# A change to a kernel

A Trainium2 kernel in Tile. Each change is traced through the code before it is run; then its result is given, and at the end why.

## The inputs

From the reference program:

~~~python
D_MODEL = 1024
BATCH = 1
SEQ = 256
DEPTH = 1
GRID_W = 64
CTX_LEN = 256
N_MOD = 6
NORM_EPS = 1e-6
MIX_WIDTH = D_MODEL
RET_HEADS = 4
RET_WIDTH = MIX_WIDTH // 2
RET_DV = RET_WIDTH // RET_HEADS
RET_DK = RET_DV // 2
RET_CHUNK = 128
DIFF_HEADS = 4
DIFF_WIDTH = MIX_WIDTH - RET_WIDTH
DIFF_DV = DIFF_WIDTH // DIFF_HEADS
DIFF_D = DIFF_DV // 2
Q_BLOCK = 128
ROPE_DIM = RET_DK
ROPE_BASE = 10000.0
RET_QK_COLS = RET_HEADS * RET_DK
IN_SPLITS = (RET_QK_COLS, 2 * RET_QK_COLS, 2 * RET_QK_COLS + RET_WIDTH, 2 * RET_QK_COLS + 2 * RET_WIDTH, 2 * RET_QK_COLS + 2 * RET_WIDTH + DIFF_WIDTH, 2 * RET_QK_COLS + 2 * RET_WIDTH + 2 * DIFF_WIDTH)
IN_COLS = 2 * RET_QK_COLS + 2 * RET_WIDTH + 3 * DIFF_WIDTH
PEER_HEADS = 8
PEER_NKEYS = 128
PEER_N_EXPERTS = PEER_NKEYS * PEER_NKEYS
PEER_QDIM = 256
PEER_HALF = PEER_QDIM // 2
PEER_TOPK = 16
PEER_BLOCK = 128
DEPTH_2 = 2
N_A = DEPTH_2 // 2
N_B = DEPTH_2 - N_A
CONV_W = 3
N_HEADS = 8
HEAD_DIM = D_MODEL // N_HEADS
def setup_inputs(seed=0):
    out = dict(first_inputs(seed))
    for name, value in second_inputs(seed + 1).items():
        if name != "x":
            out[name + "_2"] = value
    return out
def setup_inputs(seed=0):
    import zlib
    import numpy as np
    out = dict(_drawn_inputs(seed))
    spreads = {}
    factors = {'norm1_g': 5.726,
     'norm2_g': 8.0,
     'ret_norm_g': 8.0,
     'diff_qk_norm_g': 8.0,
     'diff_lambda': 4.098,
     'diff_norm_g': 8.0,
     'norm_mem_2': 8.0,
     'norm_memkv_2': 8.0,
     'norm_ffn_2': 3.593,
     'norm_final_2': 2.81,
     'kv_norm_2': 8.0}
    for name, (base, spread) in spreads.items():
        noise = np.random.default_rng([zlib.crc32(name.encode()), seed]).standard_normal(out[name].shape)
        drawn = base * np.exp(spread * noise) if base else spread * noise
        out[name] = __import__('jax').numpy.asarray(drawn.astype(out[name].dtype))
    for name, factor in factors.items():
        out[name] = (out[name] * factor).astype(out[name].dtype)
    return out
~~~

## The kernel

This version passes the check below. Parts that the changes do not touch are left out, as marked.

~~~python
from contextlib import ExitStack
import numpy as np
import concourse.bass as bass
import concourse.tile as tile
from concourse import mybir
F32 = mybir.dt.float32
F32R = mybir.dt.float32r
I32 = mybir.dt.int32
U32 = mybir.dt.uint32
AF = mybir.ActivationFunctionType
OP = mybir.AluOpType
AX = mybir.AxisListType
PSUM = bass.MemoryType.PSUM
DRAM = bass.MemoryType.DRAM
P = 128
T = 256
D = 1024
KC = 8
EPS = 1e-6
NCH = 128
NKC_FF = 22
LAM_INIT = 0.8 - 0.6
BANKS = {"mm": 3, "sc": 2, "aux": 2, "pair": 2, "fill": 1}
RATE = 1.5
DECAY = (2, 15, 10, 'h', ('g', 0))
SOON = 1
PLACE_K = 4
RAW2 = 3
MRAW = 4
# ... lines 30 to 40 stand in the diff
POS = 40
MEMK = 4
NORM1 = 0
BYP = 2
CADD = 'vector'
MIXLO = 'v'
RETLO = 'v'
AHEAD = 1
MID = 1
# ... lines 50 to 56 stand in the diff
    def __init__(self, ctx, tc, io):
        self.ctx, self.tc, self.nc, self.io = ctx, tc, tc.nc, io
        self.const = ctx.enter_context(tc.tile_pool(name="const", bufs=1))
        self.wpool = ctx.enter_context(tc.tile_pool(name="weights", bufs=2))
        self.psfill = ctx.enter_context(tc.tile_pool(name="psfill", bufs=1, space=PSUM))
        self.lo_turn = 0
        self.folding = []
        self.filler = self.steady = iter(())
        self.rate, self.due = RATE, 0
        self.adder = self.nc.gpsimd
        self.lo_plan = "v"
    def pool(self, ctx, name, bufs=1, **kw):
        return ctx.enter_context(self.tc.tile_pool(name=name, bufs=bufs, **kw))
    def banks(self, ctx, name):
        self.ps = ctx.enter_context(self.tc.tile_pool(name="psum" + name, bufs=2, space=PSUM))
    def psum(self, shape, tag="mm"):
        pool = self.psfill if tag == "fill" else self.ps
        return pool.tile(shape, F32, name=tag, tag=tag, bufs=BANKS[tag])
    def after(self, ins, other):
        self.tc.add_manual_dep(ins.ins, other.ins.name,
                               mybir.DependencyInfo(mybir.DependencyClass.NoSync, mybir.DependencyReason.DATA),
                               reason="order")
    def raw(self, src, pool=None, tag="raw", bufs=3):
        t = (pool or self.wpool).tile([P, 1024], F32, name=tag, tag=tag, bufs=bufs)
        self.nc.sync.dma_start(t, src)
        return t
    def split_w(self, raw, pool, pre, plan=None):
        nc = self.nc
        w = raw.shape[1]
        hi = pool.tile([P, w], F32R, name=pre + "hi", tag=pre + "hi", bufs=3)
        lo = pool.tile([P, w], F32R, name=pre + "lo", tag=pre + "lo", bufs=2 if pre == "w" else 3)
        self.hi_copy = nc.scalar.copy(hi, raw)
        if plan is None:
            plan = self.lo_plan[self.lo_turn % len(self.lo_plan)]
            self.lo_turn += 1
        (nc.vector if plan == "v" else nc.gpsimd).tensor_sub(lo, raw, hi)
        return hi, lo
    def weight(self, src, lo=None):
        if lo is None:
            self.due += self.rate
            while self.due >= 1:
                next(self.steady, None)
                self.due -= 1
        return self.split_w(self.raw(src), self.wpool, "w", lo)
    def mm3(self, out, pairs, first=True, last=True, late=False):
        nc = self.nc
        n = len(pairs)
        order = [(s, i) for s in range(3) for i in range(n)]
        if late:
            order.sort(key=lambda si: (si[1], si[0]))
        for j, (s, i) in enumerate(order):
            wh, wl, xh, xl = pairs[i]
            a, b = ((wh, xh), (wl, xh), (wh, xl))[s]
            self.matmul = nc.tensor.matmul(out, a, b, start=first and j == 0, stop=last and j == 3 * n - 1)
    def fill(self, n):
        for _ in range(n):
            next(self.filler, None)
    def at(self, place):
        self.fill(PLACES.get(place, 0))
        for _ in range(DECAY.count(place)):
            next(self.decaying)
    def block(self, out, src, x, cols=slice(None), lo=None, late=False, w=None):
        wh, wl = w or self.weight(src, lo)
        self.mm3(out, [(wh[:, k * P:(k + 1) * P], wl[:, k * P:(k + 1) * P],
                        x[0][:, k, cols], x[1][:, k, cols]) for k in range(KC)], late=late)
    def natural(self, tag, srcs, toks, done, lo=None):
        for _ in self.natural_steps(tag, srcs, toks, done, lo):
            pass
    def natural_steps(self, tag, srcs, toks, done, lo=None):
        nc = self.nc
        for n in range(len(srcs) // 2):
            outs = [self.psum([P, 2, T], tag) for _ in range(len(toks) // 2)]
            for q in range(2):
                wh, wl = self.weight(srcs[2 * n + q], lo)
                for i, (xh, xl) in enumerate(toks):
                    for kk in range(4):
                        k = 4 * q + kk
                        w = slice(kk * T, kk * T + T)
                        for s, (a, b) in enumerate(((xh, wh), (xl, wh), (xh, wl))):
                            self.matmul = nc.tensor.matmul(outs[i // 2][:, i % 2], a[:, k, :], b[:, w],
# ... lines 137 to 141 left out
                yield
# ... lines 143 to 177 left out
    def tracked_norm(self, pool, tag, bank="aux", urgent=False, last=None, **kw):
        last = not urgent if last is None else last
        s = self.psum([P, T], bank)
# ... lines 181 to 193 left out
    def modulated(self, pool, tags, x, r, A, Bv, h, cols):
        nc = self.nc
        for k in range(KC):
            t = pool.tile([P, T], F32, name="modt", tag=tags[k % len(tags)], bufs=2)
            nc.vector.scalar_tensor_tensor(t, x[:, k], A[:, k:k + 1], r, op0=OP.mult, op1=OP.mult)
# ... lines 199 to 215 left out
    def constants(self):
        nc, io, c = self.nc, self.io, self.const
        self.ident = c.tile([P, P], F32, name="ident")
        self.iota = c.tile([P, P], F32, name="iota")
# ... lines 220 to 228 left out
    def load_constants(self):
        nc, io = self.nc, self.io
        for t, name in ((self.ident, "ident"), (self.bmod, "b_mod"), (self.iota, "iota")):
# ... lines 232 to 240 left out
    def mod_group(self, pool, g):
# ... lines 242 to 259 left out
        def turn():
# ... lines 261 to 263 left out
            nc.vector.tensor_tensor(self.mod[:, 4 * g:4 * g + 4, :], tr,
                                    self.bmod[:, 4 * g:4 * g + 4, None].to_broadcast([P, 4, 2]), op=OP.add)
# ... lines 266 to 269 left out
    def mod_rest(self, pool, groups):
# ... lines 271 to 278 left out
        for g, half in ((g, half) for g in groups for half in range(2)):
            acc = pool.tile([P, 512], F32, name="macc", tag="macc", bufs=2)
            for k in range(KC):
# ... lines 282 to 290 left out
                yield
            c0 = 16 + 8 * g + 4 * half
            late.append((acc, slice(c0, c0 + 4)))
        for _ in range(4):
            yield
# ... lines 296 to 308 left out
    def decay(self, pool, M):
# ... lines 310 to 312 left out
        nc.sync.dma_start(d, io["decay"][None, :].to_broadcast([P, 8]))
# ... lines 314 to 332 left out
        yield
        for h in range(4):
# ... lines 335 to 343 left out
            yield
    def lam(self, pool, ls):
        nc, io = self.nc, self.io
        lp = self.load(pool, "lam", [P, 4, 64], src=io["lam"][None].to_broadcast([P, 4, 64]))
# ... lines 348 to 354 left out
    def mixer(self):
        nc, io, tc = self.nc, self.io, self.tc
        with ExitStack() as ctx:
# ... lines 358 to 364 left out
            with ExitStack() as c1:
                p1 = self.pool(c1, "mix1")
                ctxT = p1.tile([P, KC, T], F32, name="ctxT")
                self.filler = self.mem_ahead(fpool, p1)
# ... lines 369 to 371 left out
                self.mod_start(p1)
                self.at("s")
                self.lam(p1, ls)
                self.decaying = self.decay(p1, M)
                for g in range(4):
                    self.mod_group(p1, g)
# ... lines 378 to 384 left out
                r1 = self.norm(p1, self.x, "nr", bufs=2)
                r2 = self.norm(p1, ctxT, "nr", bufs=2)
# ... lines 387 to 389 left out
                bx = p1.tile([P, KC, 2], F32, name="bx")
                nc.vector.tensor_copy(bx, self.mod[:, 0:8, :])
                self.modulated(p1, ("modt",), self.x, r1, ax, bx[:, :, 0], h, X)
# ... lines 393 to 395 left out
                gates = [self.psum([P, 2, T]) for _ in range(2)]
# ... lines 397 to 400 left out
                self.modulated(p1, ("modt",), ctxT, r2, ac, bx[:, :, 1], h, C)
# ... lines 402 to 405 left out
                for _ in self.decaying:
# ... lines 407 to 440 left out
            def turned(z, kq):
                for (q, _), out in zip(z, kq):
                    self.rope_out(pool, q[:, :T], out[:, :T], cos, sin)
                return kq
            def weigh(hd, kq):
                dk, dq = kq
                es = []
                for tt in range(2):
                    e, rs = [], pool.tile([P, 6], F32, name="dsm", tag="dsm", bufs=3)
                    for p in range(2):
                        s = self.psum([P, 2 * T], "sc")
                        nc.tensor.matmul(s, dq[p * 64:p * 64 + 64, tt * P:(tt + 1) * P],
# ... lines 453 to 462 left out
            def apply(hd, es):
                aT = pool.tile([P, 4, 2, P], F32, name="aT", tag="aT", bufs=1)
                for tt, e in enumerate(es):
# ... lines 466 to 468 left out
                    nc.scalar.copy(aT[:, :, tt], tr)
# ... lines 470 to 492 left out
            rk = [pool.tile([P, 2 * T], F32, name="rk", tag="dk", bufs=2) for _ in range(2)]
            rq = [pool.tile([P, T], F32, name="rq", tag="dq", bufs=2) for _ in range(2)]
# ... lines 495 to 538 left out
            for _ in self.steady:
# ... lines 540 to 542 left out
            self.fill(20)
# ... lines 544 to 551 left out
                nc.vector.scalar_tensor_tensor(self.x[:, m], o, gate[:, m:m + 1], self.x[:, m],
                                               op0=OP.mult, op1=OP.add)
                self.track(self.x[:, m], m, ("hdy", "hna"))
                self.at(("o", m))
    def head_squared(self, pool, y):
        nc = self.nc
        ys = pool.tile([P, T], F32, name="hdy", tag="hdy", bufs=2)
        sq = pool.tile([P, T], F32, name="hna", tag="hna", bufs=2)
        nc.scalar.activation(sq, y, AF.Square)
        nc.vector.tensor_copy(ys, y)
        return ys, sq
    def head_norm(self, pool, y, g, out=None):
        nc = self.nc
        ys, sq = y
        s = self.psum([P, T], "aux")
        nc.tensor.matmul(s, self.ones, sq, start=True, stop=True)
        r = self.rstd(pool, s, P, "hn", a=sq, bufs=2)
        if out is None:
            out = ys
        nc.vector.scalar_tensor_tensor(out, ys, g, r, op0=OP.mult, op1=OP.mult)
        return out
    def squared(self, pool, o, n):
        nc = self.nc
        w = n * T
        q = pool.tile([P, w], F32, name=f"qkq{n}", tag=f"qkq{n}", bufs=2)
        sq = pool.tile([P, w], F32, name=f"qkr{n}a", tag=f"qkr{n}a", bufs=1)
        nc.scalar.copy(q, o)
        nc.scalar.activation(sq, q, AF.Square)
        return q, sq
    def qk_norm(self, pool, z, bd, g, out, n):
        nc = self.nc
        q, sq = z
        w = n * T
        s = self.psum([P, w], "aux")
        nc.tensor.matmul(s, bd, sq, start=True, stop=True)
        r = self.rstd(pool, s, 64, f"qkr{n}", (P, w), a=sq)
        if n == 2:
            nc.vector.scalar_tensor_tensor(out[:, T:], q[:, T:], g, r[:, T:], op0=OP.mult, op1=OP.mult)
        nc.vector.scalar_tensor_tensor(q[:, :T], q[:, :T], g, r[:, :T], op0=OP.mult, op1=OP.mult)
    def peer(self):
        nc, io = self.nc, self.io
        with ExitStack() as ctx:
            self.banks(ctx, "peer")
            big = self.pool(ctx, "slots")
            pool = self.pool(ctx, "peer")
            slots = big.tile([P, NCH, T], F32, name="slots")
            h = (pool.tile([P, KC, T], F32R, name="h2h"), pool.tile([P, KC, T], F32R, name="h2l"))
            space = slots[:, FREE:, :].rearrange("p c t -> p (c t)")
            at = [0]
            def take(n):
                a = space[:, at[0]:at[0] + n]
                at[0] += n
                assert at[0] <= (NCH - FREE) * T
                return a
            gctx = ExitStack()
            gpool = self.pool(gctx, "gates")
            a2 = self.scale_of(4, G_NORM2, 0, 2)
            self.modulated(gpool, ("gel", "glo"), self.x, self.r0, a2, self.mod[:, 24:32, 0], h, slice(None))
            keys = take(2048).rearrange("p (a n) -> p a n", a=16)
            nc.sync.dma_start(keys, io["keys"])
            sel = [take(3 * P).rearrange("p (a n) -> p a n", a=3) for _ in range(2)]
            selT = gpool.tile([P, 2, T], F32, name="selT")
            gate_hi, gate_ratio = gpool.tile([P, T], F32, name="gatehi"), self.r0
            qs = [take(T) for _ in range(4)]
            S = [take(4 * P).rearrange("p (a n) -> p a n", a=4) for _ in range(8)]
            def query(j):
                o = self.psum([P, T])
                self.block(o, io["w_query"][j], h)
                q = qs[j % 4]
                nc.scalar.copy(q, o)
                return q
            sps = []
            def scores(j, q):
                if j % 4 == 0:
                    sps[:] = [self.psum([P, 2, 4, P], "pair")]
                for tt in range(2):
                    nc.tensor.matmul(sps[0][:, tt, j % 4], q[:, tt * P:(tt + 1) * P], keys[:, j],
                                     start=True, stop=True)
                if j % 4 == 3:
                    for tt in range(2):
# ... lines 632 to 643 stand in the diff
                z = sets[tt]
                Sx = S[2 * hp + tt]
                v = z["v"].rearrange("p (a n) -> p a n", a=4)
                iu = z["iu"].rearrange("p (a n) -> p a n", a=4)
                w = z["w"].rearrange("p (a n) -> p a n", a=4)
                for i in range(4):
                    nc.vector.max(v[:, i, 0:8], Sx[:, i])
                    nc.vector.max_index(iu[:, i, 0:8], v[:, i, 0:8], Sx[:, i])
                    nc.vector.match_replace(w[:, i], v[:, i, 0:8], Sx[:, i], LOWEST)
# ... lines 653 to 668 stand in the diff
                    nc.vector.max_index(pu[:, i, 0:8], best[:, i, 0:8], cf[:, i])
                    nc.vector.match_replace(w2[:, i], best[:, i, 0:8], cf[:, i], LOWEST)
# ... lines 671 to 684 stand in the diff
                    nc.vector.tensor_tensor(one, one, ii[:, :, side, None, :].to_broadcast([P, 2, 16, 16]),
                                            op=OP.mult)
# ... lines 687 to 694 stand in the diff
                    e = sel[tt][:, 2].rearrange("p (h n) -> p h n", h=8)
                    top = b[:, :, 0:1].to_broadcast([P, 8, 16])
                    nc.vector.tensor_tensor(e, b, top, op=OP.subtract)
                    ex = nc.scalar.activation(e, e, AF.Exp)
                    self.after(ex, behind)
                    behind = ex
                for tt in range(2):
                    st = stats[tt]
                    e = sel[tt][:, 2].rearrange("p (h n) -> p h n", h=8)
                    nc.vector.tensor_reduce(st[:, 0:8], e, axis=AX.X, op=OP.add)
                    nc.vector.reciprocal(st[:, 8:16], st[:, 0:8])
                    nc.vector.tensor_tensor(e, e, st[:, 8:16, None].to_broadcast([P, 8, 16]), op=OP.mult)
            def turn():
                for tt in range(2):
                    cols = slice(tt * P, (tt + 1) * P)
                    tr = self.psum([P, 3, P], "pair")
                    for i in range(3):
                        nc.tensor.transpose(tr[:, i], sel[tt][:, i], self.ident)
                    nc.scalar.copy(selT[:, :, cols], tr[:, 0:2])
                    hi, ratio = gate_hi[:, cols], gate_ratio[:, cols]
                    nc.scalar.copy(hi.bitcast(F32R), tr[:, 2])
                    low, inv = stats[tt][:, 0:P], stats[tt][:, P:]
                    nc.vector.tensor_sub(low, tr[:, 2], hi)
                    nc.vector.tensor_scalar(inv, hi, 1e-36, None, op0=OP.max)
                    nc.vector.reciprocal(inv, inv)
                    nc.vector.tensor_mul(ratio, low, inv)
            def routing():
# ... lines 722 to 727 stand in the diff
                q = ahead
# ... lines 729 to 744 stand in the diff
                    yield A, Bt
            def group(g, done):
                ts = slice(g * TG, g * TG + TG)
                o = self.psum([P, TG, 2, P], "pair")
                for j in range(2):
                    while len(ready) < AHEAD and (part := next(parts, None)):
                        ready.append(part)
                    A, Bt = ready.pop(0)
                    for i in range(2):
                        nc.tensor.matmul(o[:, 2 * j + i], A[:, i], Bt[:, i], start=True, stop=True)
                lo = gpool.tile([P, TG, P], F32, name="glo", tag="glo", bufs=2)
                nc.scalar.copy(lo, o[:, :, 1])
                if done:
                    nc.vector.tensor_add(lo[:, :, :done], o[:, :, 0, :done], lo[:, :, :done])
                    sl = slots[:, :done, ts].rearrange("p c t -> p t c")
                    getattr(nc, GMUL).tensor_mul(sl, lo[:, :, :done], sl)
# ... lines 761 to 771 stand in the diff
                if half >= 2 * R1 - 1:
                    want = min(NG, -(-NG * (half - 2 * R1 + 2) // (NCH - 2 - 2 * R1)))
                    while gdone < want:
                        group(gdone, done)
                        gdone += 1
            for cp in range(NCH // 2):
                self.lo_plan = UPLAN if cp < R1 else GPLAN
                o = self.psum([P, 2, T])
                for i in range(2):
                    self.block(o[:, i], io["peer_u"][2 * cp + i], h)
                    if i == 0 and MID:
                        groups(2 * cp - 1, 2 * cp)
                if cp == NCH // 2 - 1:
                    first = self.weight(io["peer_v"][0])
                tau = gdone * TG
                sl = slots[:, 2 * cp:2 * cp + 2, :]
                if tau < T:
                    gelu = nc.scalar.activation(sl[:, :, tau:], o[:, :, tau:], AF.Gelu)
# ... lines 790 to 796 stand in the diff
                if cp == RT:
                    turn()
                groups(2 * cp, 2 * cp + 2)
            self.lo_plan = "v"
            gctx.close()
            pool = self.pool(ctx, "experts")
            acc = [self.psum([P, 2, 512], "pair") for _ in range(2)]
            if "mod_dbg" not in io:
                self.steady, self.rate = self.mod_rest(pool, (3,)), 1
            def chunk(c):
                w = self.weight(io["peer_v"][c]) if c else first
                a = pool.tile([P, T], F32R, name="acth", tag="acth", bufs=2)
                b = pool.tile([P, T], F32R, name="actl", tag="actl", bufs=2)
                nc.scalar.copy(a, slots[:, c])
                nc.vector.tensor_sub(b, slots[:, c], a)
                return a, b, w
            def product(c, th, a, b, w):
                tsl = slice(th * P, th * P + P)
                for s, (x, wt) in enumerate(((a, w[0]), (b, w[0]), (a, w[1]))):
                    for dh in range(2):
                        nc.tensor.matmul(acc[th][:, dh], x[:, tsl], wt[:, dh * 512:dh * 512 + 512],
                                         start=c == 0 and s == 0, stop=c == NCH - 1 and s == 2)
            def collect(th):
                tsl = slice(th * P, th * P + P)
                for q in range(4):
                    e = nc.scalar.copy if th or q % 2 else nc.vector.tensor_copy
                    e(ot[:, th, q * T:(q + 1) * T], acc[th][:, q // 2, q % 2 * T:q % 2 * T + T])
                for q in range(2):
                    tr = self.psum([P, 4, P])
                    for i in range(4):
                        k = 4 * q + i
                        nc.tensor.transpose(tr[:, i], ot[:, th, k * P:(k + 1) * P], self.ident)
                    for i in range(4):
                        k = 4 * q + i
                        nc.vector.scalar_tensor_tensor(self.x[:, k, tsl], tr[:, i], gate[:, k:k + 1],
                                                       self.x[:, k, tsl], op0=OP.mult, op1=OP.add)
            gate = self.mod[:, 40:48, 0]
            ot = slots[:, 0:8, :].rearrange("p (a c) t -> p a (c t)", a=2)
            for c in range(NCH - 2):
                if c == POS:
                    self.positions(pool)
                parts = chunk(c)
                for th in range(2):
                    product(c, th, *parts)
            for _ in self.steady:
                pass
            ends = [(c, chunk(c)) for c in (NCH - 2, NCH - 1)]
            for c, parts in ends:
                product(c, 0, *parts)
            product(ends[0][0], 1, *ends[0][1])
            collect(0)
            product(ends[1][0], 1, *ends[1][1])
            collect(1)
    def mem_kv(self, pool, mpool, l, key, value, norm=None):
        nc, io = self.nc, self.io
        if l == 0:
            first = self.weight(io["mem_wk"][0, 0], "v")
        hm = [pool.tile([P, KC, T], F32R, name="hm" + c, tag="hm" + c, bufs=1) for c in "hl"]
        m = mpool.tile([P, KC, T], F32, name="memx", tag="memx", bufs=1)
        for k in range(0, KC, MEMK):
            nc.sync.dma_start(m[:, k:k + MEMK], io["memT"][:, k:k + MEMK])
        for k in range(KC):
            self.gain_chunk(m[:, k], G_MEMKV + l, k, hm[0][:, k], hm[1][:, k])
        if norm is None:
            acc = pool.tile([P, T], F32, name="mracc", tag="mracc", bufs=1)
            nc.vector.tensor_mul(acc, m[:, 0], m[:, 0])
            for k in range(1, KC):
                sq = pool.tile([P, T], F32, name="mrsq", tag="mrsq", bufs=2)
                nc.vector.tensor_mul(sq, m[:, k], m[:, k])
                nc.vector.tensor_add(acc, acc, sq)
        else:
            r, rn = norm()
        yield
        for m2 in range(4):
            o = self.psum([P, 2, T], "fill")
            for i in range(2):
                self.block(o[:, i], io["mem_wk"][l, 2 * m2 + i], hm, lo=FILL_LO, late=m2 == i == 0,
                           w=first if l == m2 == i == 0 else None)
                if norm is None and m2 == 0 and i == 0:
                    s = self.psum([P, T], "aux")
# ... lines 877 to 883 left out
                yield
        toks = [(hm[0][:, :, i * P:(i + 1) * P], hm[1][:, :, i * P:(i + 1) * P]) for i in range(2)]
        yield from self.natural_steps("fill", [io["mem_wv"][l, q] for q in range(8)], toks,
# ... lines 887 to 898 left out
    def key_out(self, out, o, r):
        self.nc.vector.tensor_mul(out, o, r[:, None, :].to_broadcast([P, 2, T]))
# ... lines 901 to 903 left out
    def mem_ahead(self, pool, mpool):
# ... lines 905 to 916 left out
        yield from self.mem_kv(pool, mpool, 0, put(0, self.key_out), put(1, self.value_out))
# ... lines 918 to 964 left out
    def mem_attn(self, l, kv):
        nc, io = self.nc, self.io
        with ExitStack() as ctx:
# ... lines 968 to 972 left out
            def query(hd):
# ... lines 974 to 981 left out
                nc.vector.scalar_tensor_tensor(q, o, 1.0 / 16.0, r[:, None, :].to_broadcast([P, 2, T]),
# ... lines 983 to 986 left out
            def weigh(hd, q):
                ps = []
                for tt in range(2):
                    s = self.psum([P, T], "sc")
                    t = slice(tt * P, (tt + 1) * P)
# ... lines 992 to 995 left out
            def turned(ps):
                pT = [pool.tile([P, 2, 2, P], F32R, name="pT" + c, tag="pT" + c, bufs=2) for c in "hl"]
                for tt, p in enumerate(ps):
# ... lines 999 to 1001 left out
                    nc.scalar.copy(pT[0][:, :, tt], tr)
                    nc.vector.tensor_sub(pT[1][:, :, tt], tr, pT[0][:, :, tt])
# ... lines 1004 to 1023 left out
            def rest():
                pT = turned(ps)
                yield
                apply(3, pT)
            self.residual_l(io["mem_wo"][l], cat, 6, rest())
    def residual_l(self, blocks, act, ready=0, rest=None):
# ... lines 1030 to 1034 left out
        if rest is not None:
            for m in range(EARLY):
                if m == EARLY - 1:
                    next(rest)
                begun.append((self.psum([P, T]), self.weight(blocks[m])))
                part(m, *begun[m], range(ready))
            next(rest, None)
# ... lines 1042 to 1050 left out
    def conv_mixer(self, hook):
        nc, io = self.nc, self.io
        with ExitStack() as ctx:
# ... lines 1054 to 1057 left out
            def gate(m, o, b):
                cu = pool.tile([P, 2, T], F32, name="cu", tag="cu", bufs=2)
                nc.vector.tensor_mul(cu, o, r[:, None, :].to_broadcast([P, 2, T]))
# ... lines 1061 to 1096 left out
    def swiglu(self, l):
        nc, io = self.nc, self.io
        with ExitStack() as ctx:
# ... lines 1100 to 1103 left out
            for m in range(NKC_FF):
# ... lines 1105 to 1110 left out
                nc.vector.tensor_mul(gu, o, r[:, None, :].to_broadcast([P, 2, T]))
# ... lines 1112 to 1133 left out
    def positions(self, pool):
# ... lines 1135 to 1137 left out
        nc.sync.dma_start(pi, io["positions"].to_broadcast([R, T]))
# ... lines 1139 to 1161 left out
    def moba(self):
        nc, io = self.nc, self.io
        with ExitStack() as ctx:
# ... lines 1165 to 1209 left out
            def weigh(hd, q):
                ps = []
                for tt in range(2):
                    w = (tt + 1) * P
                    s = self.psum([P, T], "sc")
                    nc.tensor.matmul(s[:, :w], q[:, tt * P:(tt + 1) * P], kT[:, hd, :w], start=True, stop=True)
                    sm = pool.tile([P, T], F32, name="msk", tag="msk", bufs=2)
                    nc.vector.tensor_add(sm[:, :w], s[:, :w], mask[:, tt, :w])
                    ps.append(self.softmax(pool, sm[:, :w], w, "bs"))
                return ps
            def pturned(ps):
                pT = pool.tile([P, 3, P], F32, name="pT", tag="pT", bufs=2)
                tr = self.psum([P, 3, P], "aux")
                for tt, p in enumerate(ps):
                    for j in range(tt + 1):
                        nc.tensor.transpose(tr[:, 2 * j + tt - j], p[:, j * P:(j + 1) * P], self.ident)
# ... lines 1226 to 1249 left out
            def rest():
                pT = pturned(ps)
                yield
# ... lines 1253 to 1267 left out
def build(tc, io, parts=("mixer", "peer", "second")):
    nc = tc.nc
    with ExitStack() as ctx:
# ... lines 1271 to 1280 left out
        else:
            nc.sync.dma_start(b.x, io["xT"])
            with ExitStack() as c0:
                b.banks(c0, "x")
                b.sums = b.pool(c0, "ahead")
                if "second" in parts:
                    b.filler = b.mem_ahead(b.sums, b.sums)
                    b.fill(20)
# ... lines 1289 to 1298 left out
        if "second" in parts:
            with ExitStack() as c2:
# ... lines 1301 to 1303 left out
                side = b.pool(c2, "side")
                kv1, b.filler = b.mem_fill(kvp, side, 1)
# ... lines 1306 to 1312 left out
                b.fill(20)
# ... lines 1314 to 1332 left out
def shape_constants():
    f = np.float32
    c = {"ident": np.eye(P, dtype=f), "iota": np.broadcast_to(np.arange(P, dtype=f), (P, P))}
# ... lines 1336 to 1400 left out
~~~

## The check

Each version is built for the chip and then run in the instruction-level simulator with its race detector on. The run must end, and the outputs must be finite and agree with the reference within bounds. A version can fail by a data race, a semaphore race, a deadlock, NaN or inf, wrong values, a read of memory that it has not written, or a refusal by the build. The simulator fills memory that was never written with NaN and refuses most reads of bytes that still belong to an earlier tile. Tile gives a tile its slot at its first write; tiles of one tag take their slots in the order in which the code first writes them, while other ready work may be reordered; a deadlock over slots is found when the kernel is built. The race detector takes semaphore waits and drains, with what follows from them, as order. Queue order serves between TensorE's matmuls and transposes, except in the row-tile case below; on another engine it does not order a compute instruction's write after an earlier compute instruction's read, whatever the distance. It also counts as data races, when nothing orders them, two engines on one PSUM bank and 32-partition quadrant, reads included; two matmuls from different row tiles of one tiling mode into one bank and quadrant; and two Pool instructions in which different Q7 cores both read or both write the same 16 partitions, the cores being counted from each operand's start partition. A wait on an engine's compute instruction covers its earlier compute instructions. Most reads of SBUF or PSUM bytes last written under another tensor's name are refused, padding included.

## Change 1, to the kernel above

~~~diff
--- before.py
+++ after.py
@@ -30,11 +30,12 @@
 PLACES = {0: 1, 3: 1, 5: 2, 6: 1, 10: 1, 12: 1, 's': 2, 'h': 4, 'g': 10, 'n': 1, ('g', 0): 1, 'v': 4, ('d', 1): 1, ('o', 0): 3, ('o', 2): 1, ('o', 3): 1, ('o', 4): 1, ('o', 5): 4, ('o', 7): 10, ('c', 1): 1, ('c', 3): 1, ('c', 5): 1, 'ce': 1, 'm0': 1, 'mq0': 1, 'me0': 1, 'f0': 1, 'b': 2, 'bk': 1, 'bq': 1, ('mh0', 2): 1, ('bh', 0): 1, ('bh', 5): 1, ('bh', 7): 1}
 FILL_LO = 'p'
 FREE = 48
-QPLAN = ["v", "p", "p", "p"]
+QPLAN = ["p", "p", "p", "p"]
 UPLAN = "p"
 GMUL = "gpsimd"
-GPLAN = "v"
+GPLAN = "vp"
 HOT = 3
+QSTEPS, USTEPS = 2, 4
 HOOK = 1
 EARLY = 1
 QLO = 'vector'
@@ -50,7 +51,7 @@
 DE = 2, 2
 GATELO = 'v'
 ROPER = 1
-ROUTE = 13, 14, 15, 16
+ROUTE = 18, 20, 20
 LOWEST = -3.0e38
 G_NORM1, G_NORM2, G_MIX, G_MEM, G_MEMKV, G_FFN, G_KV, G_FINAL = 0, 1, 2, 4, 6, 8, 10, 11
 class Build:
@@ -632,12 +633,14 @@
                         nc.scalar.copy(S[j // 4 * 2 + tt], sps[0][:, tt])
             def small(n, dt=F32):
                 return take(n) if dt == F32 else take(n).bitcast(dt)
+            bank = self.psum([P, 512], "fill")
+            iota = bank[:, 0:P]
+            nc.vector.tensor_copy(iota, self.iota)
             sets = []
             for _ in range(2):
                 sets.append(dict(
-                    v=small(64), iu=small(64, U32), i=small(64), w=small(512), w2=small(512),
-                    cand=small(512), best=small(32), pu=small(32, U32), hu=small(32, U32), lu=small(32, U32),
-                    p1=small(32), p2=small(32), one=small(512)))
+                    v=small(64), iu=small(64, U32), w=small(512), w2=small(512),
+                    cand=small(512), pu=small(32, U32), pp=small(64, U32), one=small(512)))
             score = [small(128).rearrange("p (h n) -> p h n", h=8) for _ in range(2)]
             stats = [small(2 * P) for _ in range(2)]
             def route(hp, tt):
@@ -653,16 +656,19 @@
                     nc.vector.max(v[:, i, 8:16], w[:, i])
                     nc.vector.max_index(iu[:, i, 8:16], v[:, i, 8:16], w[:, i])
                     yield
-                nc.vector.tensor_copy(z["i"], z["iu"])
-                ii = z["i"].rearrange("p (h s n) -> p h s n", h=2, s=2)
+                mine = bank[:, P + 192 * tt:P + 192 * tt + 160]
+                nc.vector.tensor_copy(mine[:, 0:64], z["iu"])
+                ii = mine[:, 0:64].rearrange("p (h s n) -> p h s n", h=2, s=2)
                 vv = z["v"].rearrange("p (h s n) -> p h s n", h=2, s=2)
+                v0 = mine[:, 64:96].rearrange("p (h n) -> p h n", h=2)
+                nc.vector.tensor_copy(v0, vv[:, :, 0])
                 cand = z["cand"].rearrange("p (h a b) -> p h a b", h=2, a=16)
-                nc.vector.tensor_tensor(cand, vv[:, :, 0, :, None].to_broadcast([P, 2, 16, 16]),
+                nc.vector.tensor_tensor(cand, v0[:, :, :, None].to_broadcast([P, 2, 16, 16]),
                                         vv[:, :, 1, None, :].to_broadcast([P, 2, 16, 16]), op=OP.add)
                 yield
                 cf = z["cand"].rearrange("p (h n) -> p h n", h=2)
                 w2 = z["w2"].rearrange("p (h n) -> p h n", h=2)
-                best = z["best"].rearrange("p (h n) -> p h n", h=2)
+                best = score[tt][:, hp * 2:hp * 2 + 2]
                 pu = z["pu"].rearrange("p (h n) -> p h n", h=2)
                 for i in range(2):
                     nc.vector.max(best[:, i, 0:8], cf[:, i])
@@ -671,14 +677,13 @@
                     nc.vector.max(best[:, i, 8:16], w2[:, i])
                     nc.vector.max_index(pu[:, i, 8:16], best[:, i, 8:16], w2[:, i])
                     yield
-                nc.vector.tensor_scalar(z["hu"], z["pu"], 4, None, op0=OP.logical_shift_right)
-                nc.vector.tensor_scalar(z["lu"], z["pu"], 15, None, op0=OP.bitwise_and)
-                nc.vector.tensor_copy(z["p1"], z["hu"])
-                nc.vector.tensor_copy(z["p2"], z["lu"])
+                nc.vector.tensor_scalar(z["pp"][:, 0:32], z["pu"], 4, None, op0=OP.logical_shift_right)
+                nc.vector.tensor_scalar(z["pp"][:, 32:64], z["pu"], 15, None, op0=OP.bitwise_and)
+                nc.vector.tensor_copy(mine[:, 96:160], z["pp"])
                 yield
                 one = z["one"].rearrange("p (h k n) -> p h k n", h=2, k=16)
-                for side, pp in ((0, z["p1"]), (1, z["p2"])):
-                    pb = pp.rearrange("p (h k) -> p h k", h=2)
+                for side in range(2):
+                    pb = mine[:, 96 + 32 * side:128 + 32 * side].rearrange("p (h k) -> p h k", h=2)
                     nc.vector.tensor_tensor(one, pb[:, :, :, None].to_broadcast([P, 2, 16, 16]),
                                             self.iota[:, None, None, 0:16].to_broadcast([P, 2, 16, 16]),
                                             op=OP.is_equal)
@@ -687,8 +692,6 @@
                     nc.vector.tensor_reduce(sel[tt][:, side, hp * 32:hp * 32 + 32],
                                             z["one"].rearrange("p (k n) -> p k n", n=16), axis=AX.X, op=OP.add)
                     yield
-                nc.vector.tensor_copy(score[tt][:, hp * 2:hp * 2 + 2], best)
-                yield
             def gates(behind):
                 for tt in range(2):
                     b = score[tt]
@@ -722,6 +725,7 @@
                 for hp in range(4):
                     for tt in range(2):
                         yield from route(hp, tt)
+            todo = routing()
             ahead = query(0)
             for j in range(16):
                 self.lo_plan = QPLAN[j // 4]
@@ -729,16 +733,21 @@
                 if j < 15:
                     ahead = query(j + 1)
                 scores(j, q)
+                if j > 3:
+                    for _ in range(QSTEPS):
+                        next(todo)
             TG = 4
             NG = T // TG
             def hot(g):
                 for j in range(2):
                     A = gpool.tile([P, 2, P], F32R, name="ohA", tag="ohA", bufs=HOT)
                     Bt = gpool.tile([P, 2, 2, P], F32R, name="ohB", tag="ohB", bufs=HOT)
+                    t = g * TG + 2 * j
+                    nc.vector.tensor_tensor(A, iota[:, None, :].to_broadcast([P, 2, P]),
+                                            selT[:, 1, t:t + 2, None].to_broadcast([P, 2, P]), op=OP.is_equal)
                     for i in range(2):
                         t = g * TG + 2 * j + i
-                        nc.gpsimd.tensor_scalar(A[:, i], self.iota, selT[:, 1, t:t + 1], None, op0=OP.is_equal)
-                        nc.vector.tensor_scalar(Bt[:, i, 0], self.iota, selT[:, 0, t:t + 1], gate_hi[:, t:t + 1],
+                        nc.vector.tensor_scalar(Bt[:, i, 0], iota, selT[:, 0, t:t + 1], gate_hi[:, t:t + 1],
                                                 op0=OP.is_equal, op1=OP.mult)
                         nc.scalar.activation(Bt[:, i, 1], Bt[:, i, 0].bitcast(F32), AF.Copy,
                                              scale=gate_ratio[:, t:t + 1])
@@ -761,11 +770,9 @@
                 if done < NCH:
                     nc.vector.tensor_add(slots[:, done:, ts].rearrange("p c t -> p t c"), o[:, :, 0, done:],
                                          lo[:, :, done:])
-            R0, RG, RT, R1 = ROUTE
-            todo = routing()
+            RG, RT, R1 = ROUTE
             parts = (part for g in range(NG) for part in hot(g))
             ready = []
-            steps = 8 * 11
             gdone = 0
             def groups(half, done):
                 nonlocal gdone
@@ -790,7 +797,7 @@
                 if tau:
                     nc.scalar.activation(o[:, :, :tau], o[:, :, :tau], AF.Gelu)
                     nc.vector.tensor_mul(sl[:, :, :tau], o[:, :, :tau], sl[:, :, :tau])
-                for _ in range(-(-steps // R0)):
+                for _ in range(USTEPS):
                     next(todo, None)
                 if cp == RG:
                     gates(gelu)
~~~

### Trace

1. Hunks in order.
 - Constants: `QPLAN` all `"p"`; `GPLAN = "vp"`; new `QSTEPS, USTEPS = 2, 4`.
 - `ROUTE` goes from `13, 14, 15, 16` to `18, 20, 20`.
 - A PSUM tile `bank` [P,512] of tag `fill` is taken. `iota` is its columns 0:128, copied from `self.iota`. `sets` loses `i, best, hu, lu, p1, p2` and gains `pp`.
 - `route`: `mine`, 160 columns of `bank` per `tt`, holds the indices, `v0` and the positions. `best` becomes a view of `score[tt]`.
 - The final copy into `score` and its yield are removed.
 - `todo` is created before the query loop, which takes two steps per trip when `j > 3`.
 - `hot`: `A` is built by one VectorE `tensor_tensor` from `iota` and `selT`; `Bt` reads the PSUM `iota`.
 - `RG, RT, R1 = ROUTE`; `steps` is removed; each `cp` takes `USTEPS` steps.

2. PSUM space and bounds. In `peer`, `mm` holds at most [P,2,T], which is 512 fp32 or one bank, times 3. `pair` holds [P,2,4,P], two banks, times 2, making 4. `fill` is one bank. The sum is 8 of 8, and `fill` was already reserved by `self.psfill`. `mine` for tt=0 is columns 128:288 and for tt=1 is 320:480, both below 512. Inside it 0:64, 64:96 and 96:160 are disjoint. The printed `mem_kv` and `natural_steps` also take `fill` tiles, but whether an earlier holder remains is in lines left out.

3. Are the new PSUM operands legal? The Trainium skill's PSUM page allows VectorE 4-byte writes and at most one tensor input from PSUM.
 - `cand` adds `v0` (PSUM) and `vv` (SBUF): one.
 - `one` compares `pb` (PSUM) with `self.iota` (SBUF): one.
 - The multiply takes `one` (SBUF) and `ii` (PSUM): one.
 - `A` takes `iota` (PSUM) and `selT` (SBUF): one.
 - `Bt` takes `iota` with `selT` and `gate_hi` as pointer scalars: one.
 Writes to `mine` are fp32, converted from U32. Pool is removed from the `A` line, so no GpSimd operand is in PSUM. Every printed access to `bank` is on VectorE, so no second engine meets it there.

4. Data layout in `route`. `best = score[tt][:, hp*2:hp*2+2]` is [P,2,16], the rows the removed copy used to fill. Trips hp=0, 1 and 3 fill heads 0:2, 2:4 and 6:8. `pp` 0:32 holds the shifted positions and 32:64 the masked ones. `mine[:, 96 + 32*side:128 + 32*side]` selects 96:128 and then 128:160, matching that order. Each is copied before it is read.

5. Scratch space. `space` holds 80*256 = 20480 floats. Before `sets`: keys 2048, sel 768, qs 1024, S 4096, in all 7936. Each new set is 64+64+512+512+512+32+64+512 = 2272, so 4544 for two. `score` takes 256 and `stats` 512. The total is 13248, within the assert.

6. Does `todo` run too early or finish too late? The old total was 8*11 steps. One yield per route is removed, leaving 80. The query loop takes two on j=4..15, that is 24. At j=4, S[0] and S[1] were written at j=3. Twenty steps are used by the end of j=13, so j=14 starts hp=1, whose S[2] and S[3] came from j=7. After the query loop, 24 + 4*(cp+1) reaches 80 at cp=13. hp=2 begins after step 40, by when all scores exist. `next(todo)` without a default cannot exhaust 80 in 24 calls. `gates` at cp=18 therefore follows all routes in the code.

7. `ROUTE`: is `selT` written before the first `hot` part reads it? `selT` is a fresh `gpool` tile. The printed writes to it are in `turn`: `nc.scalar.copy(selT[:, :, cols], tr[:, 0:2])`. `gate_hi` is likewise written there. `turn` runs under `if cp == RT:`, near the end of the `cp` body, so at the end of cp=20.
 `groups` is called within the body after the first block, by `groups(2 * cp - 1, 2 * cp)` with `MID = 1`, and again after `turn`.
 - cp=19: the mid call has half 37 and the end call half 38. The guard `half >= 2 * R1 - 1` needs 39, so both skip.
 - cp=20: the mid call has half 39, done 40. The guard holds. `want = min(64, ceil(64 * (39 - 40 + 2) / (128 - 2 - 40)))` = ceil(64/86) = 1. With `gdone` 0, `group(0, 40)` runs.
 - Under the old constants R1=16 and RT=15, the first passing half was 31 at cp=16, one trip after `turn` at cp=15. The new values put both in one trip, with the group first.

8. What that group reads. `ready` is empty, so `next(parts, None)` enters `hot(0)`. Its first new instruction reads `selT[:, 1, t:t + 2, None]` with t=0. No write of `selT` precedes it in the code. `Bt` next reads `selT[:, 0, 0:1]` and `gate_hi[:, 0:1]`, also unwritten. Tile tracks dependencies in code order, so the later `turn` is a write after this read and cannot supply it. No schedule repairs this: the bytes are either without a slot, never written, or another tile's.

9. A second effect of the same order: `group(0, 40)` writes `slots[:, 40:, 0:4]` before `turn`. `sel[0]` begins at scratch offset 2048, which is chunk 56, so its first four entries per partition would be overwritten before being transposed. That would be wrong values, but it comes after the read of step 8. `keys` and S are already consumed by then.

10. Remaining places. The `GPLAN` and `QPLAN` changes only select VectorE or GpSimd for `tensor_sub(lo, raw, hi)`, whose operands are SBUF. The `A` shapes are [P,2,P] on all three operands, with t = 4g+2j and a last slice 254:256. The scratch is not reused by an activation until cp=24 (chunk 48). These close.

11. Weighing. The PSUM moves and the earlier routing hold on the printed lines. The certain fault is `RT` equal to `R1`: the mid-trip group at cp=20 uses `selT` and `gate_hi` ahead of `turn`. It is met before the overwritten `sel` can give wrong numbers. The forecast is a refused read of memory never written; NaN would be the other face of the same read.

Verdict before the run: it reads memory that it has not written, or goes out of bounds (chance of passing: 3 in 100).

### Result

The version read memory that it had not written, or went out of bounds.

~~~text
RuntimeError: Attempt to read data for sbuf tensor selT_3180 (id: 497) accessed memory that's potentially conflicting with
  - hdy_2697 (line 559, 
~~~

## Trying a fix

Steps 7 and 8 found it. The message's `selT_3180` (id 497) is the tile `hot(0)` reads before `turn`; having no write yet, its bytes still conflict with `hdy_2697`, whose line 559 is in `head_squared`. The message is cut there. `RT` must be below `R1`.

~~~diff
--- before.py
+++ after.py
@@ -52,5 +52,5 @@
 GATELO = 'v'
 ROPER = 1
-ROUTE = 18, 20, 20
+ROUTE = 18, 19, 20
 LOWEST = -3.0e38
 G_NORM1, G_NORM2, G_MIX, G_MEM, G_MEMKV, G_FFN, G_KV, G_FINAL = 0, 1, 2, 4, 6, 8, 10, 11
~~~

`turn` now closes trip 19, after `gates` in trip 18, and the first group comes at half 39 in trip 20, so `selT`, `gate_hi` and the ratio are written first and `sel` is consumed before its overwrite. Group counts, PSUM banks and the 13248 scratch floats stay as they were. What remains is a fault hidden behind the first read; that seems unlikely. Chance of passing: 88 in 100.

The patched version passed the check.

The run confirms that the patched version passes the whole check with the `fill` bank, the early routing and the VectorE `A` kept; it was not run on a chip. The patch cures the fault by moving the producer, rather than adding an ordering edge. It gives up only the planned trip: `turn()` comes one trip after `gates` instead of two. `R1 = 21` looks possible on the printed lines, but was not run.

## Why change 1 failed

The deciding rule, no read before the write, comes from the check and the message; the order comes from the code, since Tile takes dependencies in the order in which the code writes them.

In the original kernel RT = 15 and R1 = 16 put `turn()` one trip before the first group, and that distance protected the read. On a chip the result would be harmed (not run): by the code the first group would use leftover bytes for its one-hot comparisons and gates.

The trace in hindsight. Steps 7 and 8 decided it, and both hold. One detail of step 3 is false: the writes to `mine` are all fp32, but only the indices and positions are converted from U32, while `v0` is copied from the fp32 `v`; the write stays legal. Recounted: the 13248 scratch floats, the 80 routing steps ending at cp = 13, and ceil(64/86) = 1 all hold. Step 8 left open what the bytes would be; the message settles it as another tile's.

Step 9 understates its damage: `group(0, 40)` writes the first four columns of each chunk from 40 on, and `sel[0]` reaches into chunk 57, so its entries 256:260 would go too. `sel[1]`, at scratch offset 2432, would lose its entries 128:132, where chunk 58 begins. That second fault is absent from the patched version, because there `turn()` reads `sel` at the end of trip 19. Step 2 left earlier holders of `fill` to lines left out; the patched version keeps the `bank` tile and passes, which settles that doubt for the simulator.

To carry over. When a change retunes the trip constants of a software pipeline, compute the first trip and the place within it where the consumer's guard opens, and compare it with where the producer runs in that trip. Equal trip numbers are unsafe when the guard opens at a call that stands before the producer in that trip.
